# A change to a kernel

A Trainium2 kernel in Tile. Each change is traced through the code before it is run; then its result is given, and at the end why.

## The inputs

From the reference program:

~~~python
D_MODEL = 1024
BATCH = 1
SEQ = 2048
DEPTH = 1
HEAD_DIM = 128
MIX_WIDTH = D_MODEL
GDN_WIDTH = MIX_WIDTH // 2
RET_WIDTH = MIX_WIDTH - GDN_WIDTH
GDN_HEADS = GDN_WIDTH // HEAD_DIM
RET_HEADS = RET_WIDTH // HEAD_DIM
SHORT_CONV = 4
FFN_CONV = 3
D_FF = ((8 * D_MODEL // 3 + 255) // 256) * 256
CHUNK = 64
RET_ROPE_BASE = 10000.0
EPS = 1e-6
IN_SPLITS = (GDN_WIDTH, GDN_WIDTH, GDN_WIDTH, GDN_WIDTH, GDN_HEADS, GDN_HEADS,
             RET_WIDTH, RET_WIDTH, RET_WIDTH, RET_WIDTH)
IN_COLS = 4 * GDN_WIDTH + 2 * GDN_HEADS + 4 * RET_WIDTH
kernel_name = "hybrid_gdn_retention_convffn"
_drawn_inputs = setup_inputs
def setup_inputs(seed: int = 0) -> dict:
    key = jax.random.key(seed)
    ks = jax.random.split(key, 14)
    f32 = jnp.float32
    x = jax.random.normal(ks[0], (BATCH, SEQ, D_MODEL), f32)
    attn_norm_w = 1.0 + 0.02 * jax.random.normal(ks[1], (DEPTH, D_MODEL), f32)
    w_in = jax.random.normal(ks[2], (DEPTH, D_MODEL, IN_COLS), f32) * D_MODEL ** -0.5
    gdn_conv_w = jax.random.normal(ks[3], (DEPTH, SHORT_CONV, 3 * GDN_WIDTH), f32) * SHORT_CONV ** -0.5
    gdn_a_log = jnp.log(jax.random.uniform(ks[4], (DEPTH, GDN_HEADS), f32, minval=1.0, maxval=16.0))
    dt = jnp.exp(jax.random.uniform(ks[5], (DEPTH, GDN_HEADS), f32,
                                    minval=math.log(1e-3), maxval=math.log(1e-1)))
    gdn_dt_bias = dt + jnp.log(-jnp.expm1(-dt))
    gdn_norm_w = 1.0 + 0.02 * jax.random.normal(ks[6], (DEPTH, HEAD_DIM), f32)
    w_out = jax.random.normal(ks[7], (DEPTH, MIX_WIDTH, D_MODEL), f32) * MIX_WIDTH ** -0.5
    mlp_norm_w = 1.0 + 0.02 * jax.random.normal(ks[8], (DEPTH, D_MODEL), f32)
    w_up = jax.random.normal(ks[9], (DEPTH, D_MODEL, 2 * D_FF), f32) * D_MODEL ** -0.5
    mlp_conv_w = jax.random.normal(ks[10], (DEPTH, FFN_CONV, 2 * D_FF), f32) * FFN_CONV ** -0.5
    w_down = jax.random.normal(ks[11], (DEPTH, D_FF, D_MODEL), f32) * D_FF ** -0.5
    final_norm_w = 1.0 + 0.02 * jax.random.normal(ks[12], (D_MODEL,), f32)
    return {"x": x, "attn_norm_w": attn_norm_w, "w_in": w_in, "gdn_conv_w": gdn_conv_w,
            "gdn_a_log": gdn_a_log, "gdn_dt_bias": gdn_dt_bias, "gdn_norm_w": gdn_norm_w,
            "w_out": w_out, "mlp_norm_w": mlp_norm_w, "w_up": w_up, "mlp_conv_w": mlp_conv_w,
            "w_down": w_down, "final_norm_w": final_norm_w}
def setup_inputs(seed=0):
    import zlib
    import numpy as np
    out = dict(_drawn_inputs(seed))
    spreads = {}
    factors = {'gdn_norm_w': 6.926, 'mlp_norm_w': 4.467, 'final_norm_w': 2.89}
    for name, (base, spread) in spreads.items():
        noise = np.random.default_rng([zlib.crc32(name.encode()), seed]).standard_normal(out[name].shape)
        drawn = base * np.exp(spread * noise) if base else spread * noise
        out[name] = __import__('jax').numpy.asarray(drawn.astype(out[name].dtype))
    for name, factor in factors.items():
        out[name] = (out[name] * factor).astype(out[name].dtype)
    return out
~~~

## The kernel

This version passes the check below.

~~~python
from contextlib import ExitStack
import numpy as np
import concourse.bass as bass
import concourse.tile as tile
from concourse import mybir
from concourse._compat import with_exitstack
F32 = mybir.dt.float32
F32R = mybir.dt.float32r
AF = mybir.ActivationFunctionType
ALU = mybir.AluOpType
PSUM = bass.MemoryType.PSUM
ORDER = [("g1", 0), ("g1", 1), ("g2", 0), ("g1", 2), ("g2", 1), ("g1", 3), ("g2", 2), ("r1", 0), ("g2", 3),
         ("r2", 0), ("r1", 1), ("r2", 1)]
ALT0 = {"kd": "ah", "vp": "ah", "N": "al", "A": "al", "TT": "cc", "o": "cc"}
SUBE = "gpsimd"
NW = 6
LABEL = [None]
NRAW = 3
BUFS = {"ykq": 2, "acc": 2, "kd": 2, "vp": 2, "N": 2, "A": 2, "T": 1, "TT": 2, "Y": 1, "o": 2, "Nb": 1, "D": 1,
        "rot": 2, "mix": 4, "h": 4, "cc": 3, "ah": 4, "al": 4, "X": 2}
P = 128
S = 2048
D = 1024
KT = D // P
TB = 512
NB = S // TB
NT = TB // P
NH = 4
DFF = 2816
NF = DFF // P
EPS = 1e-6
GROUPS = [list(range(g, min(g + 4, NF))) for g in range(0, NF, 4)]
@with_exitstack
def hybrid_block(ctx, tc, x, w_kq, w_v, w_g, w_r, w_o, w_u, w_d, cols, rows, fnr, masks, rot, out):
    nc = tc.nc
    PE, ACT, DVE, POOL = nc.tensor, nc.scalar, nc.vector, nc.gpsimd
    SUB = getattr(nc, SUBE)
    cp = ctx.enter_context(tc.tile_pool(name="cp", bufs=1))
    wp = ctx.enter_context(tc.tile_pool(name="wp", bufs=2))
    ntp = ctx.enter_context(tc.tile_pool(name="ntp", bufs=2))
    ap_ = ctx.enter_context(tc.tile_pool(name="ap", bufs=2))
    sp = ctx.enter_context(tc.tile_pool(name="sp", bufs=2))
    psb = ctx.enter_context(tc.tile_pool(name="psb", bufs=4, space=PSUM))
    drp = ctx.enter_context(tc.tile_pool(name="drp", bufs=2, space=bass.MemoryType.DRAM))
    psm = ctx.enter_context(tc.tile_pool(name="psm", bufs=4, space=PSUM))
    NCOL = cols.shape[1]
    colt = cp.tile([P, NCOL], F32, name="colt")
    nc.sync.dma_start(colt, cols)
    o0 = 0
    n1w = colt[:, 0:8]
    n2w = colt[:, 8:16]
    gcw = colt[:, 16:64].rearrange("p (f t) -> p f t", t=4)
    mcw = colt[:, 64:64 + 132].rearrange("p (f t) -> p f t", t=3)
    gv127 = colt[:, 196:200]
    epsr = colt[:, 200:204]
    rowt = cp.tile([P, rows.shape[1]], F32, name="rowt")
    nc.sync.dma_start(rowt, rows)
    gnw = rowt[:, 0:128]
    alog = rowt[:, 128:132]
    dtb = rowt[:, 132:136]
    mk = cp.tile([P, 5, P], F32, name="mk")
    nc.sync.dma_start(mk, masks)
    ident = mk[:, 0, :]
    U = mk[:, 1, :]
    msk = {s: mk[:, 2 + i, :] for i, s in enumerate((32, 64))}
    eye4 = mk[:, 4, :].rearrange("p (c i) -> p c i", c=4)
    ones = cp.tile([P, P], F32, name="ones")
    POOL.memset(ones, 1.0)
    mhalf = cp.tile([P, 16], F32, name="mhalf")
    POOL.memset(mhalf, -0.5)
    phalf = cp.tile([P, 16], F32, name="phalf")
    POOL.memset(phalf, 0.5)
    eA = cp.tile([P, NH], F32, name="eA")
    ACT.activation(eA, alog, AF.Exp)
    ghalo = cp.tile([P, 12, 3], F32, name="ghalo")
    mhalo = cp.tile([P, 2 * NF, 2], F32, name="mhalo")
    Sst = [cp.tile([P, P], F32, name=f"S{h}") for h in range(NH)]
    Rst = [cp.tile([P, P], F32, name=f"R{h}") for h in range(NH)]
    for t in Sst + Rst:
        POOL.memset(t, 0.0)
    gamma = [1.0 - 2.0 ** (-5 - h) for h in range(NH)]
    WQ = 520
    def load_chunk(src):
        n = src.shape[1]
        step = WQ if n == 4 * WQ else 512
        qs = []
        for o in range(0, n, step):
            hi = wp.tile([P, WQ], F32R, tag="whi", name="whi", bufs=NW)
            lo = wp.tile([P, WQ], F32R, tag="wlo", name="wlo", bufs=NW)
            raw = wp.tile([P, WQ], F32, tag="wraw", name="wraw", bufs=NRAW)
            nc.sync.dma_start(raw[:, :step], src[:, o:o + step])
            ACT.activation(hi[:, :step], raw[:, :step], AF.Copy)
            DVE.tensor_tensor(lo[:, :step], raw[:, :step], hi[:, :step].bitcast(F32), op=ALU.subtract)
            qs.append((hi, lo))
        return qs
    def wcol(w, i, k):
        o = (k % 4) * P
        return tuple(t[:, o:o + P] for t in w[i * 2 + k // 4])
    def wrow(w, k, n):
        o = (k % 2) * n
        return tuple(t[:, o:o + n] for t in w[k // 2])
    def mm3(ps, pairs):
        n = len(pairs)
        for i, (ah, al, bh, bl) in enumerate(pairs):
            PE.matmul(ps, ah, bh, start=(i == 0), stop=False)
            PE.matmul(ps, ah, bl, start=False, stop=False)
            PE.matmul(ps, al, bh, start=False, stop=(i == n - 1))
    def al(tag, shape, dt=F32):
        return ap_.tile(shape, dt, tag=tag, name=tag, bufs=BUFS[tag])
    def bank(nm):
        return psb.tile([P, 512], F32, tag="bk", name=nm)
    def mbank(nm):
        return psm.tile([P, 512], F32, tag="mx", name=nm)
    def small(nm, n=16, bufs=2):
        return sp.tile([P, n], F32, tag=nm, name=nm, bufs=bufs)
    def norm_rstd(src, junk, nm):
        ss = small("ss" + nm, 1)
        ACT.activation(junk, src, AF.Square, accum_out=ss)
        DVE.tensor_scalar(ss, ss, 1.0 / D, EPS, op0=ALU.mult, op1=ALU.add)
        rs = small("rs" + nm, 1)
        POOL.tensor_tensor(rs, ss, mhalf[:, 0:1], op=ALU.pow)
        return rs
    def normT(get_src, wcol, nT, nm):
        xss = []
        for t in range(NT):
            src = get_src(t)
            xs = al("mix", [P, D], F32)
            rs = norm_rstd(src, xs, nm)
            DVE.tensor_scalar(xs, src, rs, None, op0=ALU.mult)
            xss.append(xs)
        for k in range(KT):
            ps = mbank("nps")
            for t in range(NT):
                PE.transpose(ps[:, t * P:(t + 1) * P], xss[t][:, k * P:(k + 1) * P], ident)
            ACT.activation(nT[:, 0, k, :], ps, AF.Copy, scale=wcol[:, k:k + 1])
            DVE.scalar_tensor_tensor(nT[:, 1, k, :], ps, wcol[:, k:k + 1], nT[:, 0, k, :].bitcast(F32),
                                     op0=ALU.mult, op1=ALU.subtract)
    def conv(ps, acc, wt, halo, first, ntap):
        ACT.activation(acc, ps, AF.Copy, scale=wt[:, ntap - 1:ntap])
        for s in range(1, ntap):
            w = wt[:, ntap - 1 - s:ntap - s]
            DVE.scalar_tensor_tensor(acc[:, s:], ps[:, :TB - s], w, acc[:, s:], op0=ALU.mult, op1=ALU.add)
        if not first:
            for s in range(1, ntap):
                w = wt[:, ntap - 1 - s:ntap - s]
                DVE.scalar_tensor_tensor(acc[:, :s], halo[:, ntap - 1 - s:], w, acc[:, :s],
                                         op0=ALU.mult, op1=ALU.add)
        DVE.tensor_copy(halo, ps[:, TB - (ntap - 1):])
    def A_items(b, st):
        items = []
        def gt(h, tag):
            if b == 0 and h is not None:
                if tag == "Nb":
                    return "ykq"
                if tag == "ykq":
                    return "h"
                if h % 2 and tag in ALT0:
                    return ALT0[tag]
            return tag
        def prologue(_):
            st["n1"] = ntp.tile([P, 2, KT, TB], F32R, tag="nT", name="n1T")
            def get(t):
                xt = al("ykq", [P, D], F32)
                nc.sync.dma_start(xt, x[b * TB + t * P: b * TB + (t + 1) * P, :])
                return xt
            normT(get, n1w, st["n1"], "n1")
            st["mix"] = [None] * 4
        items.append((None, prologue, 10))
        def tokmajor(w, ncol, evac):
            n1 = st["n1"]
            for t in range(NT):
                ps = bank("tok")
                mm3(ps[:, :ncol],
                    [(n1[:, 0, k, t * P:(t + 1) * P], n1[:, 1, k, t * P:(t + 1) * P])
                     + wrow(w, k, ncol) for k in range(KT)])
                evac(t, ps)
        def gates(g):
            def f(w):
                if g == 0:
                    st["ab"] = sp.tile([P, 2, NT, NH], F32, tag="ab", name="ab", bufs=1)
                mx = st["mix"][g] = al("mix", [P, NT, 256], F32)
                def evac(t, ps):
                    ACT.activation(mx[:, t, :], ps[:, :256], AF.Silu)
                    DVE.tensor_copy(st["ab"][:, g, t, :], ps[:, 256:260])
                tokmajor(w, 260, evac)
                POOL.tensor_tensor(mx.rearrange("p t (h d) -> p (t h) d", d=P),
                                   mx.rearrange("p t (h d) -> p (t h) d", d=P),
                                   gnw.unsqueeze(1).to_broadcast([P, NT * 2, P]), op=ALU.mult)
            return f
        for g in range(2):
            items.append((w_g[g], gates(g), 11))
        def decays(_):
            ab = st["ab"]
            a = ab[:, 0]
            bb = ab[:, 1].rearrange("p t h -> p (t h)")
            v3 = lambda t: t.rearrange("p (t h) -> p t h", h=NH)
            xa = small("xa", 16, 1)
            DVE.tensor_tensor(v3(xa), a, dtb.unsqueeze(1).to_broadcast([P, NT, NH]), op=ALU.add)
            ax = small("ax", 32, 1)
            ACT.activation(ax[:, :16], xa, AF.Abs)
            ACT.activation(ax[:, 16:], bb, AF.Abs)
            e = small("e", 32, 1)
            ACT.activation(e, ax, AF.Exp, scale=-1.0)
            t1 = small("t1", 32, 1)
            DVE.tensor_scalar(t1, e, 1.0, None, op0=ALU.add)
            ln = small("ln", 16, 1)
            ACT.activation(ln, t1[:, :16], AF.Ln)
            rt = small("rtt", 32, 1)
            DVE.reciprocal(rt, t1)
            cr = small("cr", 16, 1)
            DVE.scalar_tensor_tensor(cr, t1[:, :16], 1.0, e[:, :16], op0=ALU.subtract, op1=ALU.subtract)
            DVE.tensor_tensor(cr, cr, rt[:, :16], op=ALU.mult)
            DVE.tensor_tensor(ln, ln, cr, op=ALU.subtract)
            DVE.scalar_tensor_tensor(ln, xa, 0.0, ln, op0=ALU.max, op1=ALU.add)
            g = st["g"] = small("g")
            DVE.scalar_tensor_tensor(v3(g), v3(ln), -1.0, eA.unsqueeze(1).to_broadcast([P, NT, NH]),
                                     op0=ALU.mult, op1=ALU.mult)
            beta = st["beta"] = small("beta")
            DVE.scalar_tensor_tensor(beta, bb, 0.0, e[:, 16:], op0=ALU.is_ge, op1=ALU.max)
            DVE.tensor_tensor(beta, beta, rt[:, 16:], op=ALU.mult)
            ps = mbank("gps")
            PE.matmul(ps[:, 0:16], U, g, start=True, stop=True)
            PE.matmul(ps[:, 16:32], ones, g, start=True, stop=True)
            gc = small("gc", 32, 1)
            DVE.tensor_copy(gc, ps[:, :32])
            gd = small("gd", 16, 1)
            DVE.tensor_tensor(gd, gc[:, 16:], gc[:, :16], op=ALU.subtract)
            eg = st["eg"] = small("eg", 32)
            ACT.activation(eg, gc, AF.Exp)
            ed = st["ed"] = small("ed")
            ACT.activation(ed, gd, AF.Exp)
            neg = st["neg"] = small("neg")
            DVE.tensor_scalar(neg, eg[:, :16], -1.0, None, op0=ALU.mult)
            ps = mbank("gct")
            PE.transpose(ps[:16, :P], gc[:, :16], ident)
            gt = sp.tile([16, P], F32, tag="rt", name="gt")
            DVE.tensor_copy(gt, ps[:16, :P])
            gd_ = drp.tile([16, P], F32, tag="gdr", name="gdr")
            nc.sync.dma_start(gd_, gt)
            Dm = st["D"] = al("D", [P, 16, P], F32)
            nc.sync.dma_start(Dm.rearrange("p a b -> p (a b)"),
                              gd_.rearrange("a b -> (a b)").partition_broadcast(P))
            for c in range(NT):
                for h in range(NH):
                    j = c * NH + h
                    DVE.tensor_scalar(Dm[:, j, :], Dm[:, j, :], gc[:, j:j + 1], 0.0,
                                      op0=ALU.subtract, op1=ALU.min)
                q4 = Dm[:, c * NH:(c + 1) * NH]
                ACT.activation(q4, q4, AF.Exp)
                POOL.tensor_tensor(q4, q4, U.unsqueeze(1).to_broadcast([P, NH, P]), op=ALU.mult)
        items.append((None, decays, 5))
        def chmajor(w, i):
            n1 = st["n1"]
            ps = bank("chm")
            mm3(ps, [wcol(w, i, k) + (n1[:, 0, k, :], n1[:, 1, k, :]) for k in range(KT)])
            return ps
        def gdn_kq(h):
            def f(w):
                hd = st["hd", h] = {}
                ykq = hd["ykq"] = al(gt(h, "ykq"), [P, 2, TB], F32)
                ss = hd["ss"] = small("sskq", 8)
                pst = []
                for i in range(2):
                    ps = chmajor(w, i)
                    ci = (4 if i == 0 else 0) + h
                    acc = al("acc", [P, TB], F32)
                    conv(ps, acc, gcw[:, ci], ghalo[:, ci], b == 0, 4)
                    ACT.activation(ykq[:, i], acc, AF.Silu)
                    ps = mbank("kqtr")
                    pst.append(ps)
                    for c in range(NT):
                        PE.transpose(ps[:, c * P:(c + 1) * P], ykq[:, i, c * P:(c + 1) * P], ident)
                    for c in range(NT):
                        jk = sp.tile([P, P], F32, tag="rt", name="jk")
                        ACT.activation(jk, ps[:, c * P:(c + 1) * P], AF.Square,
                                       accum_out=ss[:, i * 4 + c:i * 4 + c + 1])
                DVE.tensor_scalar(ss, ss, EPS, None, op0=ALU.add)
                brk = hd["brk"] = small("brk", 4)
                nbrk = hd["nbrk"] = small("nbrk", 4)
                bh = st["beta"].rearrange("p (t h) -> p h t", h=NH)[:, h]
                DVE.reciprocal(brk, ss[:, :4])
                DVE.tensor_tensor(brk, brk, bh, op=ALU.mult)
                DVE.tensor_scalar(nbrk, brk, -1.0, None, op0=ALU.mult)
                sk = hd["sk"] = small("sk", 4)
                POOL.tensor_tensor(sk, ss[:, :4], phalf[:, :4], op=ALU.pow)
                ps = pst[0]
                kd = hd["kd"] = al(gt(h, "kd"), [P, TB], F32)
                for c in range(NT):
                    ACT.activation(kd[:, c * P:(c + 1) * P], ps[:, c * P:(c + 1) * P], AF.Copy,
                                   scale=st["ed"][:, c * NH + h:c * NH + h + 1])
                At = hd["A"] = al(gt(h, "A"), [P, TB], F32)
                Nt = hd["N"] = al(gt(h, "N"), [P, TB], F32)
                for cc in range(2):
                    ps = mbank("kk")
                    for c1 in range(2):
                        c = cc * 2 + c1
                        PE.matmul(ps[:, c1 * 256:(c1 + 1) * 256].rearrange("p (a t) -> p a t", a=2),
                                  ykq[:, 0, c * P:(c + 1) * P], ykq[:, :, c * P:(c + 1) * P],
                                  start=True, stop=True)
                    for c1 in range(2):
                        c = cc * 2 + c1
                        DVE.scalar_tensor_tensor(Nt[:, c * P:(c + 1) * P], ps[:, c1 * 256:c1 * 256 + P],
                                                 nbrk[:, c:c + 1], st["D"][:, c * NH + h, :],
                                                 op0=ALU.mult, op1=ALU.mult)
                        DVE.tensor_tensor(At[:, c * P:(c + 1) * P], ps[:, c1 * 256 + P:c1 * 256 + 256],
                                          st["D"][:, c * NH + h, :], op=ALU.mult)
            return f
        def gdn_v(h):
            def f(w):
                hd = st["hd", h]
                ps = chmajor(w, 0)
                acc = al("acc", [P, TB], F32)
                conv(ps, acc, gcw[:, 8 + h], ghalo[:, 8 + h], b == 0, 4)
                ACT.activation(acc, acc, AF.Silu)
                ps = mbank("vtr")
                for c in range(NT):
                    PE.transpose(ps[:, c * P:(c + 1) * P], acc[:, c * P:(c + 1) * P], ident)
                vp = hd["vp"] = al(gt(h, "vp"), [P, TB], F32)
                for c in range(NT):
                    ACT.activation(vp[:, c * P:(c + 1) * P], ps[:, c * P:(c + 1) * P], AF.Copy,
                                   scale=hd["sk"][:, c:c + 1])
            return f
        v4 = lambda t: t.rearrange("p (c d) -> p c d", d=P)
        bc4 = lambda m: m.unsqueeze(1).to_broadcast([P, NT, P])
        def gdn_base(h):
            def f(_):
                hd = st["hd", h]
                Nt = hd["N"]
                z1 = drp.tile([NT, 4, 32, 32], F32, tag="z1", name="z1")
                for k in range(4):
                    sl = slice(k * 32, (k + 1) * 32)
                    nc.sync.dma_start(z1[:, k].rearrange("c j i -> j c i"), v4(Nt)[sl, :, sl])
                Nb = al(gt(h, "Nb"), [P, 32, 32], F32)
                nc.sync.dma_start(Nb.rearrange("p j i -> p (j i)"),
                                  z1.rearrange("c k j i -> (c k) (j i)").unsqueeze(1).to_broadcast([16, 8, 1024]))
                XX = al("X", [P, 2 * P])
                X = XX[:, :P].rearrange("p (c i) -> p c i", c=4)
                tm = XX[:, P:2 * P].rearrange("p (c i) -> p c i", c=4)
                SUB.tensor_copy(X, eye4)
                for j in range(31):
                    n = 31 - j
                    SUB.tensor_tensor(tm[:, :, :n], Nb[:, j:j + 1, j + 1:].to_broadcast([P, 4, n]),
                                      X[:, :, j:j + 1].to_broadcast([P, 4, n]), op=ALU.mult)
                    SUB.tensor_tensor(X[:, :, j + 1:], X[:, :, j + 1:], tm[:, :, :n], op=ALU.add)
                z2 = drp.tile([NT, 4, 32, 32], F32, tag="z2", name="z2")
                nc.sync.dma_start(z2.rearrange("c k (g a) i -> (c k g) (a i)", g=8), X.rearrange("p c i -> p (c i)"))
                TT = hd["TT"] = al(gt(h, "TT"), [P, TB], F32)
                POOL.memset(TT, 0.0)
                for k in range(4):
                    sl = slice(k * 32, (k + 1) * 32)
                    nc.sync.dma_start(v4(TT)[sl, :, sl], z2[:, k].rearrange("c j i -> j c i"))
                T = hd["T"] = al("T", [P, TB])
                DVE.transpose(T, TT)
            return f
        def gdn_lvl(h, s):
            def f(_):
                hd = st["hd", h]
                Nt, T, TT = hd["N"], hd["T"], hd["TT"]
                ps = mbank("yps")
                for c in range(NT):
                    sl = slice(c * P, (c + 1) * P)
                    PE.matmul(ps[:, sl], Nt[:, sl], T[:, sl], start=True, stop=True)
                Y = al("Y", [P, TB], F32)
                DVE.tensor_tensor(v4(Y), v4(ps), bc4(msk[s]), op=ALU.mult)
                if s < 64:
                    ps1 = mbank("typs")
                    for c in range(NT):
                        sl = slice(c * P, (c + 1) * P)
                        PE.matmul(ps1[:, sl], TT[:, sl], Y[:, sl], start=True, stop=True)
                ps2 = mbank("ttps")
                for c in range(NT):
                    sl = slice(c * P, (c + 1) * P)
                    PE.matmul(ps2[:, sl], Y[:, sl], TT[:, sl], start=True, stop=True)
                if s < 64:
                    DVE.tensor_tensor(T, ps1, T, op=ALU.add)
                DVE.tensor_tensor(TT, ps2, TT, op=ALU.add)
            return f
        def gdn_rec(h, c):
            def f(_):
                hd = st["hd", h]
                j = c * NH + h
                sl = slice(c * P, (c + 1) * P)
                if c == 0:
                    hd["o"] = al(gt(h, "o"), [P, TB], F32)
                    hd["so"] = small("so", 4)
                o, ykq, vp = hd["o"], hd["ykq"], hd["vp"]
                ps = mbank("ks")
                PE.matmul(ps[:, :P], ykq[:, 0, sl], Sst[h], start=True, stop=True)
                PE.matmul(ps[:, P:2 * P], ykq[:, 1, sl], Sst[h], start=True, stop=True)
                DVE.scalar_tensor_tensor(vp[:, sl], ps[:, :P], st["neg"][:, j:j + 1], vp[:, sl],
                                         op0=ALU.mult, op1=ALU.add)
                ACT.activation(o[:, sl], ps[:, P:2 * P], AF.Copy, scale=st["eg"][:, j:j + 1])
                ps = mbank("wps")
                PE.matmul(ps[:, :P], hd["TT"][:, sl], vp[:, sl], start=True, stop=True)
                u = sp.tile([P, P], F32, tag="u", name="u")
                DVE.tensor_scalar(u, ps[:, :P], hd["brk"][:, c:c + 1], None, op0=ALU.mult)
                ps = mbank("sps")
                PE.matmul(ps[:, :P], hd["kd"][:, sl], u, start=True, stop=True)
                DVE.scalar_tensor_tensor(Sst[h], Sst[h], st["eg"][:, 16 + j:17 + j], ps[:, :P],
                                         op0=ALU.mult, op1=ALU.add)
                ps = mbank("ops")
                PE.matmul(ps[:, :P], hd["A"][:, sl], u, start=True, stop=True)
                DVE.tensor_tensor(o[:, sl], ps[:, :P], o[:, sl], op=ALU.add)
                jk = sp.tile([P, P], F32, tag="rt", name="jk")
                ACT.activation(jk, o[:, sl], AF.Square, accum_out=hd["so"][:, c:c + 1])
            return f
        def gdn_fin(h):
            def f(_):
                hd = st["hd", h]
                so = hd["so"]
                qe = small("qe", 4)
                DVE.tensor_scalar(qe, hd["ss"][:, 4:8], P * EPS, None, op0=ALU.mult)
                DVE.scalar_tensor_tensor(so, so, 1.0 / P, qe, op0=ALU.mult, op1=ALU.add)
                fr = small("fr", 4)
                POOL.tensor_tensor(fr, so, mhalf[:, :4], op=ALU.pow)
                mx = st["mix"][h // 2]
                hs = slice((h % 2) * P, (h % 2 + 1) * P)
                for c in range(NT):
                    DVE.scalar_tensor_tensor(mx[:, c, hs], hd["o"][:, c * P:(c + 1) * P], fr[:, c:c + 1],
                                             mx[:, c, hs], op0=ALU.mult, op1=ALU.mult)
            return f
        def ret_rot(p, which):
            tag = "kd" if which == "k" else "N"
            def f(w):
                dst = [al(tag, [P, TB], F32) for _ in range(2)]
                for i in range(2):
                    st["rh", 2 * p + i, which] = dst[i]
                def evac(t, ps):
                    rt = al("rot", [P, 2, P])
                    nc.sync.dma_start(rt, rot[b, t])
                    for i in range(2):
                        src = ps[:, i * P:(i + 1) * P]
                        tt = sp.tile([P, P], F32, tag="rt", name="rtmp")
                        DVE.tensor_tensor(tt, src, rt[:, 0, :], op=ALU.mult)
                        d = dst[i][:, t * P:(t + 1) * P]
                        DVE.tensor_tensor(d.rearrange("p (a s) -> p a s", s=2),
                                          src.rearrange("p (a s) -> p a s", s=2)[:, :, ::-1],
                                          rt[:, 1, :].rearrange("p (a s) -> p a s", s=2), op=ALU.mult)
                        POOL.tensor_tensor(d, d, tt, op=ALU.add)
                tokmajor(w, 256, evac)
            return f
        def ret_v(p):
            def f(w):
                dst = [al("vp", [P, TB], F32) for _ in range(2)]
                for i in range(2):
                    st["rh", 2 * p + i, "v"] = dst[i]
                def evac(t, ps):
                    for i in range(2):
                        ACT.activation(dst[i][:, t * P:(t + 1) * P], ps[:, i * P:(i + 1) * P], AF.Copy,
                                       scale=gv127[:, 2 * p + i:2 * p + i + 1])
                tokmajor(w, 256, evac)
            return f
        def ret_g(p):
            def f(w):
                mx = st["mix"][2 + p] = al("mix", [P, NT, 256], F32)
                def evac(t, ps):
                    ACT.activation(mx[:, t, :], ps[:, :256], AF.Silu)
                tokmajor(w, 256, evac)
            return f
        def ret_head(h):
            def f(_):
                k, q, v = (st["rh", h, n] for n in "kqv")
                kq = al("ykq", [P, 2, TB], F32)
                for i, s in enumerate((k, q)):
                    ps = mbank("rtr")
                    for c in range(NT):
                        PE.transpose(ps[:, c * P:(c + 1) * P], s[:, c * P:(c + 1) * P], ident)
                    ACT.activation(kq[:, i], ps, AF.Copy)
                At = al("A", [P, TB], F32)
                ps = mbank("rkk")
                for c in range(NT):
                    sl = slice(c * P, (c + 1) * P)
                    PE.matmul(ps[:, sl], kq[:, 0, sl], kq[:, 1, sl], start=True, stop=True)
                DVE.scalar_tensor_tensor(v4(At), v4(ps), float(gamma[h] ** -128), bc4(U), op0=ALU.mult, op1=ALU.mult)
                ps = mbank("ro")
                o = al("o", [P, TB], F32)
                so = small("rso", 4)
                for c in range(NT):
                    sl = slice(c * P, (c + 1) * P)
                    PE.matmul(ps[:, sl], At[:, sl], v[:, sl], start=True, stop=False)
                    PE.matmul(ps[:, sl], kq[:, 1, sl], Rst[h], start=False, stop=True)
                    ps1 = mbank("rr")
                    PE.matmul(ps1[:, :P], k[:, sl], v[:, sl], start=True, stop=True)
                    DVE.scalar_tensor_tensor(Rst[h], Rst[h], float(gamma[h] ** 128), ps1[:, :P],
                                             op0=ALU.mult, op1=ALU.add)
                ACT.activation(o, ps, AF.Copy)
                for c in range(NT):
                    jk = sp.tile([P, P], F32, tag="rt", name="jk")
                    ACT.activation(jk, o[:, c * P:(c + 1) * P], AF.Square, accum_out=so[:, c:c + 1])
                fr = small("rfr", 4)
                DVE.tensor_scalar(so, so, 1.0 / P, epsr[:, h:h + 1], op0=ALU.mult, op1=ALU.add)
                POOL.tensor_tensor(fr, so, mhalf[:, :4], op=ALU.pow)
                mx = st["mix"][2 + h // 2]
                hs = slice((h % 2) * P, (h % 2 + 1) * P)
                for c in range(NT):
                    DVE.scalar_tensor_tensor(mx[:, c, hs], o[:, c * P:(c + 1) * P], fr[:, c:c + 1],
                                             mx[:, c, hs], op0=ALU.mult, op1=ALU.mult)
            return f
        def g1(h):
            return [(w_kq[h], gdn_kq(h), 17), (w_v[h], gdn_v(h), 6), (None, gdn_base(h), 0)]
        def g2(h):
            return ([(None, gdn_lvl(h, s), 2) for s in (32, 64)] + [(None, gdn_rec(h, c), 1) for c in range(NT)]
                    + [(None, gdn_fin(h), 0)])
        def r1(p):
            return [(w_r[4 * p + i], fn, 11)
                    for i, fn in enumerate((ret_rot(p, "k"), ret_rot(p, "q"), ret_v(p), ret_g(p)))]
        def r2(p):
            return [(None, ret_head(2 * p + i), 4) for i in range(2)]
        for op, i in ORDER:
            items += {"g1": g1, "g2": g2, "r1": r1, "r2": r2}[op](i)
        return items
    def B_items(b, st):
        items = []
        def mixt(_):
            mT = st["mT"] = ntp.tile([P, 2, KT, TB], F32R, tag="nT", name="mixT")
            for k in range(KT):
                mx = st["mix"][k // 2]
                hs = slice((k % 2) * P, (k % 2 + 1) * P)
                ps = mbank("mxt")
                for c in range(NT):
                    PE.transpose(ps[:, c * P:(c + 1) * P], mx[:, c, hs], ident)
                ACT.activation(mT[:, 0, k, :], ps, AF.Copy)
                DVE.tensor_tensor(mT[:, 1, k, :], ps, mT[:, 0, k, :].bitcast(F32), op=ALU.subtract)
            st["h"] = []
            for t in range(NT):
                ht = al("h", [P, D])
                nc.sync.dma_start(ht, x[b * TB + t * P: b * TB + (t + 1) * P, :])
                st["h"].append(ht)
        items.append((None, mixt, 4))
        def wout(dc):
            def f(w):
                mT = st["mT"]
                for t in range(NT):
                    ps = bank("wo")
                    mm3(ps[:, :256],
                        [(mT[:, 0, k, t * P:(t + 1) * P], mT[:, 1, k, t * P:(t + 1) * P])
                         + wrow(w, k, 256) for k in range(KT)])
                    hs = st["h"][t][:, dc * 256:(dc + 1) * 256]
                    DVE.tensor_tensor(hs, ps[:, :256], hs, op=ALU.add)
            return f
        for dc in range(4):
            items.append((w_o[dc], wout(dc), 11))
        def n2(_):
            st["n2"] = ntp.tile([P, 2, KT, TB], F32R, tag="nT", name="n2T")
            normT(lambda t: st["h"][t], n2w, st["n2"], "n2")
        items.append((None, n2, 10))
        return items
    def C_items(b, st):
        items = []
        def up(f):
            def fn(w):
                n2 = st["n2"]
                accs = []
                for i in range(2):
                    ps = bank("up")
                    mm3(ps, [wcol(w, i, k) + (n2[:, 0, k, :], n2[:, 1, k, :]) for k in range(KT)])
                    acc = al("cc", [P, TB])
                    ci = i * NF + f
                    conv(ps, acc, mcw[:, ci], mhalo[:, ci], b == 0, 3)
                    accs.append(acc)
                ACT.activation(accs[0], accs[0], AF.Silu)
                DVE.tensor_tensor(accs[1], accs[0], accs[1], op=ALU.mult)
                ah = al("ah", [P, TB], F32R)
                alo = al("al", [P, TB], F32R)
                ACT.activation(ah, accs[1], AF.Copy)
                DVE.tensor_tensor(alo, accs[1], ah.bitcast(F32), op=ALU.subtract)
                st["act", f] = (ah, alo)
            return fn
        def down(g, dh):
            fl = GROUPS[g]
            def fn(w):
                for t in range(NT):
                    ps = bank("dn")
                    mm3(ps, [(st["act", f][0][:, t * P:(t + 1) * P], st["act", f][1][:, t * P:(t + 1) * P],
                               w[i][0][:, :512], w[i][1][:, :512])
                             for i, f in enumerate(fl)])
                    hs = st["h"][t][:, dh * 512:(dh + 1) * 512]
                    DVE.tensor_tensor(hs, ps, hs, op=ALU.add)
            return fn
        for g, fl in enumerate(GROUPS):
            for f in fl:
                items.append((w_u[f], up(f), 10.4))
            for dh in range(2):
                n = len(fl) * 512
                off = dh * 1024 if len(fl) == 2 else 0
                idx = 2 * g + (dh if len(fl) == 4 else 0)
                items.append((w_d[idx][:, off:off + n], down(g, dh), 10.4 * len(fl) / 4))
        def fin(_):
            fnw = al("mix", [P, D], F32)
            nc.sync.dma_start(fnw, fnr)
            for t in range(NT):
                ht = st["h"][t]
                jk = al("ykq", [P, D], F32)
                rs = norm_rstd(ht, jk, "nf")
                DVE.scalar_tensor_tensor(ht, ht, rs, fnw, op0=ALU.mult, op1=ALU.mult)
                nc.sync.dma_start(out[b * TB + t * P: b * TB + (t + 1) * P, :], ht)
        items.append((None, fin, 0))
        return items
    def merge(la, lb):
        ta = sum(i[2] for i in la) or 1
        tb = sum(i[2] for i in lb) or 1
        tagged = []
        c = 0
        for i in la:
            tagged.append((c / ta, 0, i))
            c += i[2]
        c = 0
        for i in lb:
            tagged.append((c / tb, 1, i))
            c += i[2]
        tagged.sort(key=lambda t: (t[0], t[1]))
        return [t[2] for t in tagged]
    sts = [dict() for _ in range(NB)]
    seq = A_items(0, sts[0])
    for b in range(NB):
        seq += B_items(b, sts[b])
        ci = C_items(b, sts[b])
        seq += merge(A_items(b + 1, sts[b + 1]), ci) if b + 1 < NB else ci
    LA = 1
    order = [i for i, it in enumerate(seq) if it[0] is not None]
    loaded = {}
    nxt = 0
    done = 0
    for i, it in enumerate(seq):
        LABEL[0] = i, it[1].__qualname__.split(".")[-3] if it[1].__qualname__.count("<locals>") > 2 else it[1].__name__
        while nxt < len(order) and nxt <= done + LA:
            loaded[order[nxt]] = load_chunk(seq[order[nxt]][0])
            nxt += 1
        if it[0] is not None:
            it[1](loaded.pop(i))
            done += 1
        else:
            it[1](None)
def _consts():
    i = np.arange(P)
    m = np.zeros((P, 5, P), np.float32)
    m[:, 0] = np.eye(P)
    m[:, 1] = (i[:, None] <= i[None, :])
    def lvl(s):
        a, c = i[:, None], i[None, :]
        return ((a // (2 * s) == c // (2 * s)) & (a // s % 2 == 1) & (c // s % 2 == 0)).astype(np.float32)
    m[:, 2], m[:, 3] = lvl(32), lvl(64)
    m[:, 4] = np.eye(32, dtype=np.float32).reshape(8, P)[i % 8]
    lin = np.arange(64, dtype=np.float32) / np.float32(63)
    ang = np.repeat((np.float32(1.0) / np.power(np.float32(10000.0), lin)).astype(np.float32), 2)
    ph = np.arange(S, dtype=np.float32)[:, None] * ang[None, :]
    cos = np.cos(ph.astype(np.float64)).astype(np.float32)
    sin = np.sin(ph.astype(np.float64)).astype(np.float32)
    sin[:, 0::2] *= -1
    rot = np.stack([cos, sin]).reshape(2, NB, NT, P, P).transpose(1, 2, 3, 0, 4)
    g = 1.0 - 2.0 ** (-5.0 - np.arange(4))
    gv = g[None, :] ** (127.0 - i[:, None]) * P ** -0.5
    er = EPS * g[None, :] ** (-2.0 * (i[:, None] + 1.0))
    return m, np.ascontiguousarray(rot), gv.astype(np.float32), er.astype(np.float32)
def _pack2(a, b):
    return np.concatenate([_pack(a, KT), _pack(b, KT)], 1)
def _pack(w, kt):
    c = w.shape[1]
    return np.ascontiguousarray(w.reshape(kt, P, c).transpose(1, 0, 2).reshape(P, kt * c))
def kernel(**inputs):
    import concourse.bacc as _bacc
    from concourse.bass_utils import run_bass_kernel_spmd as _run
    inp = {k: np.asarray(v) for k, v in inputs.items()}
    w_in = inp["w_in"][0]
    w_kq, w_v, w_r = [], [], []
    for h in range(NH):
        a = h * P
        w_kq.append(_pack2(w_in[:, 512 + a:640 + a], w_in[:, a:a + P]))
        w_v.append(_pack(w_in[:, 1024 + a:1152 + a], KT))
    w_g = [_pack(np.concatenate([w_in[:, 1536 + 256 * g:1792 + 256 * g], w_in[:, 2048 + 4 * g:2052 + 4 * g]], 1), KT)
           for g in range(2)]
    for p in range(2):
        for base in (2568, 2056, 3080, 3592):
            w_r.append(_pack(w_in[:, base + 256 * p:base + 256 * (p + 1)], KT))
    w_o = [_pack(inp["w_out"][0][:, 256 * d:256 * (d + 1)], KT) for d in range(4)]
    wu = inp["w_up"][0]
    w_u = [_pack2(wu[:, f * P:(f + 1) * P], wu[:, DFF + f * P:DFF + (f + 1) * P])
           for f in range(NF)]
    wd = inp["w_down"][0]
    w_d = []
    for fl in GROUPS:
        blk = wd[fl[0] * P:(fl[-1] + 1) * P]
        cs = [_pack(blk[:, 512 * d:512 * (d + 1)], len(fl)) for d in range(2)]
        w_d += cs if len(fl) == 4 else [np.concatenate(cs, 1)]
    masks, rot, gv, er = _consts()
    cols = np.concatenate([
        inp["attn_norm_w"][0].reshape(KT, P).T,
        inp["mlp_norm_w"][0].reshape(KT, P).T,
        inp["gdn_conv_w"][0].reshape(4, 12, P).transpose(2, 1, 0).reshape(P, 48),
        inp["mlp_conv_w"][0].reshape(3, 2 * NF, P).transpose(2, 1, 0).reshape(P, 6 * NF),
        gv, er], 1)
    row = np.concatenate([inp["gdn_norm_w"][0], inp["gdn_a_log"][0], inp["gdn_dt_bias"][0]])
    rows = np.broadcast_to(row[None], (P, row.shape[0]))
    arrs = {
        "x": inp["x"][0], "w_kq": np.stack(w_kq), "w_v": np.stack(w_v), "w_g": np.stack(w_g),
        "w_r": np.stack(w_r), "w_o": np.stack(w_o), "w_u": np.stack(w_u), "w_d": np.stack(w_d),
        "cols": cols, "rows": rows, "fnr": np.broadcast_to(inp["final_norm_w"][None], (P, D)), "masks": masks, "rot": rot,
    }
    nc = _bacc.Bacc("TRN2", target_bir_lowering=False, num_devices=1, dynamic_dma_scratch_size=1024)
    arrays, args = {}, []
    for name, a in arrs.items():
        a = np.ascontiguousarray(a)
        arrays[f"in_{name}"] = a
        args.append(nc.dram_tensor(f"in_{name}", a.shape, mybir.dt.from_np(a.dtype), kind="ExternalInput").ap())
    args.append(nc.dram_tensor("out_0_dram", (S, D), F32, kind="ExternalOutput").ap())
    with tile.TileContext(nc) as tc:
        hybrid_block(tc, *args)
    r = _run(nc, [arrays], core_ids=[0])
    return r.results[0]["out_0_dram"].reshape(1, S, D)
~~~

## The check

Each version is built for the chip and then run in the instruction-level simulator with its race detector on. The run must end, and the outputs must be finite and agree with the reference within bounds. A version can fail by a data race, a semaphore race, a deadlock, NaN or inf, wrong values, a read of memory that it has not written, or a refusal by the build. The simulator fills memory that was never written with NaN and refuses most reads of bytes that still belong to an earlier tile. Tile gives a tile its slot at its first write; tiles of one tag take their slots in the order in which the code first writes them, while other ready work may be reordered; a deadlock over slots is found when the kernel is built.

## Change 1, to the kernel above

~~~diff
--- before.py
+++ after.py
@@ -9,9 +9,11 @@
 AF = mybir.ActivationFunctionType
 ALU = mybir.AluOpType
 PSUM = bass.MemoryType.PSUM
-ORDER = [("g1", 0), ("g1", 1), ("g2", 0), ("g1", 2), ("g2", 1), ("g1", 3), ("g2", 2), ("r1", 0), ("g2", 3),
+ORDER0 = [("g1", 0), ("g1", 1), ("r1", 0), ("g2", 0), ("g1", 2), ("r2", 0), ("g2", 1), ("g1", 3), ("g2", 2), ("r1", 1), ("g2", 3),
+          ("r2", 1)]
+ORDER = [("g1", 0), ("g1", 1), ("g2", 0), ("g1", 2), ("g2", 1), ("g1", 3), ("g2", 2), ("g2", 3), ("r1", 0),
          ("r2", 0), ("r1", 1), ("r2", 1)]
-ALT0 = {"kd": "ah", "vp": "ah", "N": "al", "A": "al", "TT": "cc", "o": "cc"}
+ALT0 = {"kd": "ah", "vp": "cc", "N": "al", "ykq": "h", "A": "al", "o": "ah"}
 SUBE = "gpsimd"
 NW = 6
 LABEL = [None]
@@ -149,13 +151,11 @@
     def A_items(b, st):
         items = []
         def gt(h, tag):
-            if b == 0 and h is not None:
+            if b == 0:
+                if h is None:
+                    return ALT0.get(tag, tag)
                 if tag == "Nb":
-                    return "ykq"
-                if tag == "ykq":
                     return "h"
-                if h % 2 and tag in ALT0:
-                    return ALT0[tag]
             return tag
         def prologue(_):
             st["n1"] = ntp.tile([P, 2, KT, TB], F32R, tag="nT", name="n1T")
@@ -422,7 +422,7 @@
         def ret_rot(p, which):
             tag = "kd" if which == "k" else "N"
             def f(w):
-                dst = [al(tag, [P, TB], F32) for _ in range(2)]
+                dst = [al(gt(None, tag), [P, TB], F32) for _ in range(2)]
                 for i in range(2):
                     st["rh", 2 * p + i, which] = dst[i]
                 def evac(t, ps):
@@ -441,7 +441,7 @@
             return f
         def ret_v(p):
             def f(w):
-                dst = [al("vp", [P, TB], F32) for _ in range(2)]
+                dst = [al(gt(None, "vp"), [P, TB], F32) for _ in range(2)]
                 for i in range(2):
                     st["rh", 2 * p + i, "v"] = dst[i]
                 def evac(t, ps):
@@ -460,20 +460,20 @@
         def ret_head(h):
             def f(_):
                 k, q, v = (st["rh", h, n] for n in "kqv")
-                kq = al("ykq", [P, 2, TB], F32)
+                kq = al(gt(None, "ykq"), [P, 2, TB], F32)
                 for i, s in enumerate((k, q)):
                     ps = mbank("rtr")
                     for c in range(NT):
                         PE.transpose(ps[:, c * P:(c + 1) * P], s[:, c * P:(c + 1) * P], ident)
                     ACT.activation(kq[:, i], ps, AF.Copy)
-                At = al("A", [P, TB], F32)
+                At = al(gt(None, "A"), [P, TB], F32)
                 ps = mbank("rkk")
                 for c in range(NT):
                     sl = slice(c * P, (c + 1) * P)
                     PE.matmul(ps[:, sl], kq[:, 0, sl], kq[:, 1, sl], start=True, stop=True)
                 DVE.scalar_tensor_tensor(v4(At), v4(ps), float(gamma[h] ** -128), bc4(U), op0=ALU.mult, op1=ALU.mult)
                 ps = mbank("ro")
-                o = al("o", [P, TB], F32)
+                o = al(gt(None, "o"), [P, TB], F32)
                 so = small("rso", 4)
                 for c in range(NT):
                     sl = slice(c * P, (c + 1) * P)
@@ -506,7 +506,7 @@
                     for i, fn in enumerate((ret_rot(p, "k"), ret_rot(p, "q"), ret_v(p), ret_g(p)))]
         def r2(p):
             return [(None, ret_head(2 * p + i), 4) for i in range(2)]
-        for op, i in ORDER:
+        for op, i in (ORDER if b else ORDER0):
             items += {"g1": g1, "g2": g2, "r1": r1, "r2": r2}[op](i)
         return items
     def B_items(b, st):
@@ -703,7 +703,7 @@
         arrays[f"in_{name}"] = a
         args.append(nc.dram_tensor(f"in_{name}", a.shape, mybir.dt.from_np(a.dtype), kind="ExternalInput").ap())
     args.append(nc.dram_tensor("out_0_dram", (S, D), F32, kind="ExternalOutput").ap())
-    with tile.TileContext(nc) as tc:
+    with tile.TileContext(nc, schedule_with_timeline_sim=True) as tc:
         hybrid_block(tc, *args)
     r = _run(nc, [arrays], core_ids=[0])
     return r.results[0]["out_0_dram"].reshape(1, S, D)
~~~

### Trace

1. The hunks, in order.
 - Constants: `ORDER0` is added for block 0. `ORDER` now has `("g2", 3)` before `("r1", 0)`. `ALT0` becomes kd→ah, vp→cc, N→al, ykq→h, A→al, o→ah.
 - `gt`: in block 0, `h is None` gives `ALT0.get(tag, tag)`. A GDN head keeps its own tags, except Nb→h.
 - `ret_rot`: two k tiles go through `gt(None, "kd")`, two q tiles through `gt(None, "N")`.
 - `ret_v`: two v tiles go through `gt(None, "vp")`.
 - `ret_head`: `kq`, `At` and `o` go through `gt(None, ...)`.
 - The loop takes `ORDER if b else ORDER0`.
 - `TileContext` gets `schedule_with_timeline_sim=True`.

2. Completeness of the orders. `ORDER0` holds g1 0..3, g2 0..3, r1 0..1 and r2 0..1, twelve entries with no repeats. Each g1 precedes its g2: g1 2 is fifth and g2 2 is ninth, g1 3 is eighth and g2 3 is eleventh. r1 0 is third and r2 0 is sixth; r1 1 is tenth and r2 1 is twelfth. The new `ORDER` also has twelve distinct entries with producers first. Dictionary keys such as `st["rh", h, n]` and `st["hd", h]` therefore exist when read. `mix[2]` is set in r1 0 and `mix[3]` in r1 1, both before their r2.

3. Name scope. `decays` has a local `gt = sp.tile(...)`, which binds only inside `decays`. Do the retention functions see the helper? `ret_rot`, `ret_v` and `ret_head` never assign `gt`, so the closure finds the function of `A_items`. Its `b` is the argument of that call and not a loop variable. Closed.

4. GDN tags in block 0. Each of kd, vp, N, A, TT, ykq and o has `BUFS` 2, where odd heads formerly borrowed other tags. Can a third head be live?
 - g1 0 and g1 1 take slots 0 and 1 of each but `o`, which is first written in `gdn_rec`.
 - g2 0 holds the last reads of `ykq`, `kd`, `A`, `TT`, `vp` (in `gdn_rec`), of N (in `gdn_lvl`) and of o (in `gdn_fin`). It comes before g1 2.
 - g1 2 reuses slot 0, g2 1 frees slot 1, g1 3 takes slot 1, and g2 2 and g2 3 close the sequence.

 Never more than two heads are live, and each reuse waits on readers that stand earlier in the code. The prologue's four `ykq` x tiles are released by `normT` first.

5. Tag `T` has one slot. In g1 1, `DVE.transpose(T, TT)` writes T1 while T0 is read in g2 0, which now stands after r1 0. Is there a cycle? T1 waits for `gdn_lvl(0, 64)`. That level needs N0, TT0 and `mx` banks. Between T1's allocation and the level, r1 0 allocates `bk` banks, `rot`, `rt`, ah, al, cc and mix[2], and none of its values depends on T1. Tiles of other tags may pass T1, so g2 0 proceeds. T2 (g1 2) waits for g2 1, with r2 0 between; T3 waits for g2 2 directly. r2 0 takes `mx` banks before g2 1 does, but every reader of them is a retention instruction that needs no T. No cycle.

6. Retention tags in block 0, slot by slot.
 - `ah`, 4 slots: k0, k1, o0, o1, then k2, k3, o2, o3. k2 takes k0's slot. k0's last read is the `rr` matmul of `ret_head(0)`, earlier in the code. o2 takes a slot of a tile last read in r2 0, earlier in the code too.
 - `al`, 4 slots: q0, q1, A0, A1, q2, q3, A2, A3. The same pattern holds.
 - `cc`, 3 slots: v0, v1, v2, v3. v2 takes the free third slot. v3 takes v0's slot, whose last reads are in `ret_head(0)`.
 - `h`, 4 slots: Nb0, Nb1, Nb2, kq0, kq1, Nb3, kq2, kq3. The fifth, kq1, reuses Nb0's slot, long finished in `gdn_base(0)`. Nb3 follows Nb1, kq2 follows Nb2, and kq3 follows kq0.

 Every retired tile's last reader precedes the new writer in the code.

7. Does the handover to B(0) and C(0) keep this? `mixt` writes four `h` tiles after kq3; the slots wait on finished heads only. `up` takes cc, ah and al after all block 0 attention items. A(1), merged with C(0), has b=1, so `gt` returns plain tags and leaves h, ah, al and cc to C(0). Nb returns to its own slot there. This prevents a clash with the long-lived `st["h"]`.

8. Blocks 1 to 3. Retention shares kd, N, vp, A, ykq and o with GDN. g2 3 now stands before r1 0, so k0 and k1 take two kd slots whose heads 2 and 3 have ended. r1 1 writes kd after r2 0 has read both. Block b+1's g1 0 follows r2 1, and `fin` writes its `ykq` junk tiles after the last head. No slot waits on a later item apart from T, which repeats step 5.

9. The `mix` tag. `fin` writes `fnw` when mix[0..3] of the next block are held. Those are read by the transposes of the later `mixt`. Does that meet `h` in a loop? The `mixt` transposes need `mx` banks and an `nT` slot, freed when n1 and n2 are done; its `h` writes come after and wait for `fin`. The transposes do not wait for `h`, so fnw gets a slot and `fin` ends. The merge places `fin` at fraction 1.0, behind every A item, whatever the internal order.

10. Weight slots. Items r1 0 load four pieces each against `NW` 6. With `LA = 1` the next item's pieces can wait on the current item's matmuls. Those need `bk` banks, whose evacuations in block 0 write ah, al, cc and mix[2], all free. For g1 2, the silu into ykq waits on g2 0, which takes no weight. No loop forms.

11. Shapes and contents. `kq` [P, 2, 512] fp32 is 4096 bytes, equal to the `h` tile [P, 1024]. k, q, v, At and o are [P, 512], 2048 bytes, equal to ah, al and cc. Nb is 4096 bytes in `h`. No tag grows and no tag is added, so SBUF is unchanged. All tiles are fully written before their reads: `kq[:, i]` for i=0,1, `At` in one instruction, `o` by one copy, and k/q/v for t=0..3. The F32 view in tags shared with F32R is only a slot; each tile has its own dtype.

12. Engines and PSUM. No compute instruction is added. Per the Trainium skill's PSUM page, a start clears a whole bank's bits. In `ro` each column range ends its two-matmul sum before the next starts, and `rr` is in another bank. Sst and Rst stay per head and advance c=0..3, so moving retention earlier alters no value.

13. `schedule_with_timeline_sim=True` affects the builder's choice of order. The printed lines do not show its handling and the Trainium skill does not say. Data and slot dependencies still apply, so no fault can be drawn from it; it remains the main uncertainty.

14. Weighing. No race, overflow, stale read or slot cycle was found. The riskiest new access is v3 on the three-slot `cc` tag. It is closed by `ORDER0`, which puts `("r2", 0)` before `("r1", 1)`. Next comes T1 waiting across r1 0, closed because `al("T", ...)` feeds nothing in r1 0. The forecast is a pass, with residual doubt over the scheduler option.

Verdict before the run: it passes the check (chance of passing: 88 in 100).

### Result

The version passed the check.

## Why change 1 passed

A near version deadlocked:

~~~text
DeadlockException: Deadlock detected!
Tile rot_2851 (needed by I-2852, InstDMACopy from kernel.py::430) is waiting for a slot of tag 'rot' (without tag= or offset=, a tile's tag is its name) of pool 'ap' (bufs=2); all of that tag's slots are held by rot_2781, rot_2816.
Tile TT_2635 (needed by I-2636, InstMemset from kernel.py::348) is waiting for a slot of tag 'TT' (without tag= or offset=, a tile's tag is its name) of pool 'ap' (bufs=2); all of that tag's slots are held by TT_1140, TT_2114.
[cut]
~~~

From that version to this one:

~~~diff
--- before.py
+++ after.py
@@ -14,5 +14,5 @@
 ORDER = [("g1", 0), ("g1", 1), ("g2", 0), ("g1", 2), ("g2", 1), ("g1", 3), ("g2", 2), ("g2", 3), ("r1", 0),
          ("r2", 0), ("r1", 1), ("r2", 1)]
-ALT0 = {"kd": "ah", "vp": "cc", "N": "al", "ykq": "h"}
+ALT0 = {"kd": "ah", "vp": "cc", "N": "al", "ykq": "h", "A": "al", "o": "ah"}
 SUBE = "gpsimd"
 NW = 6
@@ -467,5 +467,5 @@
                         PE.transpose(ps[:, c * P:(c + 1) * P], s[:, c * P:(c + 1) * P], ident)
                     ACT.activation(kq[:, i], ps, AF.Copy)
-                At = al("A", [P, TB], F32)
+                At = al(gt(None, "A"), [P, TB], F32)
                 ps = mbank("rkk")
                 for c in range(NT):
@@ -474,5 +474,5 @@
                 DVE.scalar_tensor_tensor(v4(At), v4(ps), float(gamma[h] ** -128), bc4(U), op0=ALU.mult, op1=ALU.mult)
                 ps = mbank("ro")
-                o = al("o", [P, TB], F32)
+                o = al(gt(None, "o"), [P, TB], F32)
                 so = small("rso", 4)
                 for c in range(NT):
~~~

The weak place is `r2 0` in `ORDER0`. It runs while head 1 is unfinished (`g2 1` comes later) and head 2 has just been written, so both `A` slots belong to heads 1 and 2.

The near version wrote `At = al("A", ...)` there. That `At` must wait until `gdn_rec(1, c)` has read A1. That recurrence writes head 1's `o`, which under the plain tag comes after the retention heads' `o`. The first retention `o` is copied from `ro`, whose matmuls read `At`. The `mx` banks close the same circle, because `ro` is first written before head 1's `yps`.

The message fits: `TT_2635` waits on `TT_1140` and `TT_2114`, likely heads 3, 1 and 2, so `g2 1` never finished. `rot_2851` likely is `r1 1` stuck behind the same stop. The printed part never names `A` or `o`, so the link rests on the lines that differ.

In this version `gt(None, "A")` gives `al` and `gt(None, "o")` gives `ah`. Their four slots hold q0, q1, A0, A1 and k0, k1, o0, o1, with no unfinished GDN head among them.

The deciding rule is first-write order within a tag, with a slot freed only after its tile's last use. The order comes from the stated check, and the message shows slots being held.

On a chip. No chip run of this version is shown, and a pass in the simulator leaves that open.

The trace in hindsight. The forecast was right. Step 6 decided it: it listed the `al` and `ah` slots in order and showed each old reader ahead of the new writer. Step 14 ranked v3 on `cc` as riskiest, while the near run points to `At` and `o`; the trace never asked what those tags would do if left shared with GDN.

Step 4 is false in "where odd heads formerly borrowed other tags" as applied to `ykq`: in block 0 the earlier `gt` returned `"h"` for every head, even ones included.

Step 8 is false in "No slot waits on a later item apart from T": as step 9 itself says, `fnw` in `fin` waits for a `mix` slot that is read last in the later `mixt`. Step 9 shows why that wait closes no circle.

Step 13 rested on the unprinted handling of `schedule_with_timeline_sim=True`. The result settles that doubt for this build, along with the slot doubts over `T` and `mix`.

To carry over. When work is moved between the two halves of another pipeline that shares its tags, list each tag's first writes in code order and check that every slot's old reader does not itself need a later write of that tag, or a later write of a second shared tag or a PSUM bank that waits in turn on the new tile.
